# A change to a kernel

A Trainium2 kernel in raw Bass. Each change is traced through the code before it is run; then its result is given, and at the end why.

## The inputs

From the reference program:

~~~python
D_MODEL = 1024
BATCH = 1
SEQ = 512
DEPTH = 1
DEC_BATCH = 1
DEC_SEQ = 64
PAST_LEN = 512
CHUNK = 64
HEAD_DIM = 64
A_HEADS = 8
A_KV_HEADS = 2
A_GROUP = A_HEADS // A_KV_HEADS
WINDOW = 128
WIN_CHUNKS = WINDOW // CHUNK
B_HEADS = 4
D_FF = 2816
ROPE_THETA = 10000.0
RMS_EPS = 1e-6
Q_BLOCK = 128
A_Q_COLS = A_HEADS * HEAD_DIM
A_KV_COLS = A_KV_HEADS * HEAD_DIM
B_QK_COLS = 2 * B_HEADS * HEAD_DIM
B_V_COLS = B_HEADS * 2 * HEAD_DIM
IN_COLS = A_Q_COLS + 2 * A_KV_COLS + 2 * B_QK_COLS + B_V_COLS
MIX_WIDTH = A_Q_COLS + B_V_COLS
SCALE = HEAD_DIM ** -0.5
NEG = -1e30
kernel_name = "hybrid_swa_sink_diff_attn_macaron_step"
~~~

The reference program's inputs, by name, type and shape:

~~~text
x_prompt: float32 [1, 512, 1024]
x_sample: float32 [1, 64, 1024]
cache_a_k: float32 [1, 1, 128, 2, 64]
cache_a_v: float32 [1, 1, 128, 2, 64]
cache_b_k: float32 [1, 1, 512, 8, 64]
cache_b_v: float32 [1, 1, 512, 4, 128]
ffn1_norm: float32 [1, 1024]
ffn1_w_gate: float32 [1, 1024, 2816]
ffn1_w_up: float32 [1, 1024, 2816]
ffn1_w_down: float32 [1, 2816, 1024]
mix_norm: float32 [1, 1024]
w_in: float32 [1, 1024, 2304]
attn_sinks: float32 [1, 8]
lambda_q1: float32 [1, 64]
lambda_k1: float32 [1, 64]
lambda_q2: float32 [1, 64]
lambda_k2: float32 [1, 64]
subln_norm: float32 [1, 128]
w_out: float32 [1, 1024, 1024]
ffn2_norm: float32 [1, 1024]
ffn2_w_gate: float32 [1, 1024, 2816]
ffn2_w_up: float32 [1, 1024, 2816]
ffn2_w_down: float32 [1, 2816, 1024]
final_norm: float32 [1024]
~~~

## The kernel

This version passes the check below. Parts that the changes do not touch are left out, as marked.

~~~python
import concourse.bass as bass
import numpy as np
from concourse import mybir
from contextlib import ExitStack
FP32 = mybir.dt.float32
FP32R = mybir.dt.float32r
ALU = mybir.AluOpType
ACT = mybir.ActivationFunctionType
AX = mybir.AxisListType
P = 128
D_MODEL, D_FF = 1024, 2816
SEQ, DEC = 512, 64
TOK = SEQ + DEC
HALF = TOK // 2
CHUNK, HEAD = 64, 64
PAST, A_PAST = 512, 128
KD = D_MODEL // P
KF = D_FF // P
CHUNK_F = KF // 2
PLAIN = 4
KH = KD // 2
PAIRS = 4
B_HEADS = 4
SEQ_TILES = SEQ // P
TOK_TILES = SEQ_TILES + 1
V_COLS = 640
V_HALF = V_COLS // 2
V_K = KD // 2
RAW_SLOTS = 3
RAW_WIDTH = 2 * KD * P
PART = KH * P
PARTS = 7
EPS = 1e-6
NEG = -1e30
SCALE = HEAD ** -0.5
LAM_INIT = 0.2
BANK = 512
TILES = ["ka", "qa0", "qa1", "qa2", "qa3"] + [f"{n}b{h}" for h in range(B_HEADS) for n in "kq"]
FILL_START, FILL_A, FILL_B, LEAD = 3, (2, 2, 2, 2.5), (3.2, 3.2, 3.2, 3.2), 2
V_BLOCKS = 4
def make_counts():
    loads, groups, units, split_after = {}, {}, {}, []
    at = [0, 0, 0]
    def place(key, n_groups, n_units):
        loads[key], groups[key], units[key] = at
        at[0] += 1
        at[1] += n_groups
        at[2] += n_units
        split_after.append(at[1])
    for ffn in range(2):
# ... lines 51 to 67 left out
LOAD, GROUP, UNIT, SPLIT_AFTER = make_counts()
FFN1_UNITS = UNIT[("v", 0)]
SPLIT_X, SPLIT_Y, SPLIT_Z = 0, 2176, 1024
def split_base(key):
    kind = key[0]
    if kind == "qk" and key[1] == len(TILES) - 1:
        return SPLIT_Z
    return (SPLIT_X, SPLIT_Y)[key[-1] % 2]
# ... lines 76 to 78 left out
        _, ffn, f, part = key
# ... lines 80 to 83 left out
        _, ffn, c, d = key
# ... lines 85 to 93 left out
    return UNIT[("out", d - 2)] + 1 if d >= 2 else UNIT[("qk", len(TILES) - 3 + d)] + 1
GENERIC = [("v", c) for c in range(V_BLOCKS)] + [("qk", b) for b in range(len(TILES))]
GENERIC += [("out", d) for d in range(KD)] + [("gu", 1, 0, 0), ("gu", 1, 0, 1)]
def two_on(key):
    return GENERIC[GENERIC.index(key) + 2]
def block_width(key):
    if key[0] == "v":
        return V_K * V_HALF
    return CHUNK_F * P if key[0] == "dn" else KD * P
WARM_UP = 12
Y_GP = 2
def make_schedule():
    units, rounds = [], []
    for t in range(PAIRS):
        units += [("A", t, 0), ("A", t, 1), ("As", t, 0)]
    for h in range(B_HEADS):
        units += [("Bs", h, 0)] + [("B", h, i) for i in range(SEQ_TILES)] + [("L", h, 0)]
    events, done, owed, ended = [], [0], [0], [False]
    steps = (len(TILES) + 1) * KD - 1
    def step():
        heads = sum(e[0] == "L" for e in events)
        if done[0] >= min(steps, len(TILES) * KD + PAIRS + heads):
            return False
        events.append(("k", done[0] // KD, done[0] % KD))
        done[0] += 1
        return True
    def fill(n):
        owed[0] += n
        if events[-1][0] != "k" and ended[0]:
            ended[0] = False
            return
        while owed[0] >= 1 and step():
            owed[0] -= 1
            if done[0] % KD == 0:
                ended[0] = True
                break
    def score(n):
        kind, t, _ = units[n]
        last = TILES.index(f"qa{t}" if kind[0] == "A" else f"qb{t}")
        while done[0] < (last + 1) * KD + LEAD and step():
            owed[0] = max(owed[0] - 1, 0)
        events.append(("S", n))
# ... lines 136 to 146 left out
        for part in range(parts):
# ... lines 148 to 172 left out
UNITS, ROUNDS, EVENTS = make_schedule()
def leaves_after(n, part):
    kind, _, i = UNITS[n]
    return kind[1:] == "s" or (kind == "A" and i == 1 and part == 1) or (kind == "B" and i == SEQ_TILES - 1)
def hybrid_step(nc, a, o):
    stack = ExitStack()
    with stack:
        def sb(name, shape, dt=FP32, where=stack):
            return where.enter_context(nc.sbuf_tensor(name, shape, dt))
        def sem(name):
            return stack.enter_context(nc.semaphore(name))
# ... lines 184 to 187 left out
        rrow = sb("rrow", [P, TOK])
        sq = sb("sq", [P, TOK])
        ssq = sb("ssq", [P, TOK])
        ones = sb("ones", [P, P])
        eps = sb("eps", [P, 1])
        gains = sb("gains", [P, 4, KD])
        with ExitStack() as ffn_mem:
            c_hi = sb("c_hi", [P, KH, PARTS, HALF], FP32R, ffn_mem)
            c_lo = sb("c_lo", [P, KH, PARTS, HALF], FP32R, ffn_mem)
            h_hi = sb("h_hi", [P, CHUNK_F, TOK], FP32R, ffn_mem)
            h_lo = sb("h_lo", [P, CHUNK_F, TOK], FP32R, ffn_mem)
            comb = sb("comb", [P, 2 * KH, HALF], FP32, ffn_mem)
            gate = sb("gate", [P, TOK], FP32, ffn_mem)
            up = sb("up", [P, TOK], FP32, ffn_mem)
            snap_g = sb("snap_g", [P, 2, 2, HALF], FP32, ffn_mem)
            snap_u = sb("snap_u", [P, 2, HALF], FP32, ffn_mem)
        w_sum = comb[:].rearrange("p c n -> p (c n)")[:, 0:4 * PART].rearrange("p (s n) -> p s n", s=4)
        X_AT = CHUNK_F - KD
        with ExitStack() as att_mem:
            def am(name, shape, dt=FP32):
                return sb(name, shape, dt, att_mem)
            u_hi = am("u_hi", [P, KD, TOK], FP32R)
            u_lo = am("u_lo", [P, KD, TOK], FP32R)
            mix_hi = am("mix_hi", [P, KD, TOK], FP32R)
            k_all_b = am("k_all_b", [P, B_HEADS, PAST + DEC])
            k_b = am("k_b", [P, 2, SEQ])
            v_new = am("v_new", [P, TOK_TILES, V_COLS])
            v_past_b = am("v_past_b", [P, SEQ_TILES, BANK])
            probs = am("probs", [P, 2, 2 * BANK])
            trig = am("trig", [P, 2, TOK])
            q_a = am("q_a", [P, 2, SEQ])
            q_b = am("q_b", [P, 2, SEQ])
            probs_t = am("probs_t", [P, 2, BANK])
            ident = am("ident", [P, P])
            mix_lo = am("mix_lo", [P, KD, TOK], FP32R)
            o_b = am("o_b", [P, 2, TOK_TILES, P])
            sq_o = am("sq_o", [P, TOK_TILES, P])
            k_a = am("k_a", [P, SEQ])
            q_diag = am("q_diag", [P, 2, P])
            k_all_a = am("k_all_a", [P, A_PAST + DEC])
            v_past_a = am("v_past_a", [P, P])
            small = am("small", [P, 16 + 4 + 1 + 4 * HEAD])
            ident2 = am("ident2", [P, DEC])
            diag = am("diag", [P, DEC])
            st = am("st", [P, 2, 8, 4])
# ... lines 233 to 240 left out
        acc = stack.enter_context(nc.psum_tensor("acc", [P, 8, BANK], FP32))
        NORM_BANK, FINAL_BANK = 6, 0
# ... lines 243 to 251 left out
        comb_ready = sem("comb_ready")
        chi_ready = sem("chi_ready")
        c_ready = sem("c_ready")
# ... lines 255 to 259 left out
        ssq_zero = sem("ssq_zero")
        sq_ready = sem("sq_ready")
        ssq_added = sem("ssq_added")
        uhi_ready = sem("uhi_ready")
        u_ready = sem("u_ready")
# ... lines 265 to 311 left out
        def norms_u(phase):
            return KD * phase
        T_BANK, O_BANK = 6, 7
        V_BANK = [0, 1, 2, 3, 7]
        V_SUM_BANK, TOK_SUM_BANK = 4, 6
        A_BANK, B_BANK, C_BANK = (0, 4), (1, 5), (2, 6)
        PRODUCTS = ((A_BANK, 0), (C_BANK, 3), (A_BANK, 4), (B_BANK, 1), (A_BANK, 5), (C_BANK, 2), (A_BANK, 6))
        P1, P5, P6, P2, P7, P3, P4 = range(PARTS)
        def side(f):
            return (f - PLAIN if f < CHUNK_F else f - CHUNK_F) % 2
        def pairs_before(ffn, f):
            return (KF - PLAIN) * ffn + f - PLAIN
        def down_bank(d):
            return 4 + 2 * (d % 2)
        def sums_free(ffn, f):
            if f == PLAIN:
                return UNIT[("gu", ffn, PLAIN - 1, 0)] + 1, UNIT[("gu", ffn, PLAIN - 1, 1)] + 1
            if f == CHUNK_F:
                return UNIT[("dn", ffn, 0, KD - 2)] + 1, UNIT[("dn", ffn, 0, KD - 1)] + 1
            former = UNIT[("st", ffn, f - 1)]
            return former + P2 + 1, former + P3 + 1
        def first_of_chunk(f):
            return f in (PLAIN, CHUNK_F)
        def last_of_chunk(f):
            return f % CHUNK_F == CHUNK_F - 1
        def part_cols(n):
            return slice(n * PART, (n + 1) * PART)
        def tile_bank(b):
            return T_BANK if b == 1 else 0
        def tile_users(b):
            name = TILES[b]
            return [n for n, u in enumerate(UNITS) if u[0] != "L" and (
                name == "ka" and u[0][0] == "A" or name == f"qa{u[1]}" and u[0][0] == "A"
                or name[1] == "b" and int(name[2]) == u[1] and u[0][0] == "B")]
# ... lines 346 to 356 left out
        def wait_outputs_left(pe, n):
            if UNITS[n][0][0] == "A":
                pe.wait_ge(mix_ready, mix_count[n])
            else:
                pe.wait_ge(o_copied, copy_count[n])
        def mix_tile(n):
            return UNITS[n][1] + (PAIRS if UNITS[n][0] == "L" else 0)
        def pair(n):
            return 2 + 2 * (order_at[n] % 2)
        def wait_scores_banks(pe, n):
            if order_at[n] < 2:
                return
            former = bank_order[order_at[n] - 2]
            if UNITS[former][0] == "L":
                pe.wait_ge(mix_ready, mix_count[former])
            else:
                pe.wait_ge(exp_done, score_at[former] + 1)
        @block.sync
        def _(sp):
            def load_block(key, src, width):
                at = LOAD[key]
                if at >= RAW_SLOTS:
                    sp.wait_ge(split_ready, SPLIT_AFTER[at - RAW_SLOTS])
                sp.dma_start(raw[at % RAW_SLOTS][:, 0:width], src).then_inc(raw_in[at % RAW_SLOTS], 16)
            def load_gate_up(ffn, f, part):
                load_block(("gu", ffn, f, part), a[("w1gu", "w2gu")[ffn]][f, :, part, :], KD * P)
# ... lines 383 to 453 left out
        def _(pe):
            def block_ready(key):
                pe.wait_ge(split_ready, GROUP[key] + 1)
            def feature_products(bank, base, k_in_block, hi, lo, k, first, last, token_halves=(0, 1)):
                col = base + k_in_block * P
                for n, (w_part, x_part) in enumerate(((w_hi, hi), (w_hi, lo), (w_lo, hi))):
                    for t in token_halves:
                        m = nc.tensor.matmul(acc[:, bank + t, 0:HALF], w_part[:, col:col + P],
                                             x_part[:, k, t * HALF:(t + 1) * HALF],
                                             start=first and n == 0, stop=last and n == 2)
                return m
            def norm_sums(norm, bank):
                pe.wait_ge(ssq_added, KD * (norm + 1))
                for t in range(2):
                    m = nc.tensor.matmul(acc[:, bank + t, 0:HALF], ones[:], ssq[:, t * HALF:(t + 1) * HALF],
                                         start=True, stop=True)
                m.then_inc(sum_done, 1)
            def gate_up_block(ffn, f, part):
# ... lines 472 to 474 left out
                if f >= 2:
                    pe.wait_ge((g_out, u_out)[part], KF * ffn + f - 1)
                elif ffn and f == 0:
                    pe.wait_ge(res_ready, 2 * KD - 1 + part)
                elif f == 1 and part == 1:
                    pe.wait_ge(rms_done, NORMS_BEFORE[ffn] + 1)
                for k in range(KD):
                    if f == 0 and part == 0:
                        pe.wait_ge(u_ready, norms_u(2 * ffn) + k + 1)
                    if f == 0 and part == 1 and k == 2:
                        norm_sums(2 * ffn, NORM_BANK)
                    m = feature_products(bank, split_base(key), k, h_hi, h_lo, X_AT + k, k == 0, k == KD - 1)
                m.then_inc(block_used, 1)
            def wait_pair_banks(ffn, f, n):
                if n not in (P1, P5, P2):
                    return
                if f in (PLAIN, PLAIN + 1):
                    pe.wait_ge(u_out, KF * ffn + f - 1)
                elif f == CHUNK_F + 1:
# ... lines 494 to 500 left out
            def pair_products(ffn, f):
                group = GROUP[("st", ffn, f)]
                snaps = 4 * pairs_before(ffn, f)
                for n, (banks, c) in enumerate(PRODUCTS):
                    pe.wait_ge(split_ready, group + {P1: 2, P5: 1, P6: 1, P2: 2, P7: 3, P3: 3, P4: 4}[n])
                    wait_pair_banks(ffn, f, n)
                    if n in (P6, P7, P3, P4):
                        pe.wait_ge(snapped, snaps + {P6: 1, P3: 2, P7: 3, P4: 4}[n])
                    for k in range(KH):
                        if f == PLAIN:
                            pe.wait_ge(c_ready, KH * ffn + k + 1)
                        col = n * PART + k * P
                        for e, (w_part, x_part) in enumerate(((w_hi, c_hi), (w_hi, c_lo), (w_lo, c_hi))):
# ... lines 514 to 517 left out
            def wait_down_bank(ffn, c, d):
                last = CHUNK_F * (c + 1) - 1
                if d == 0:
                    pe.wait_ge(c21_out, pairs_before(ffn, last - 1) + 1)
                if d < 2:
                    pe.wait_ge(g_out, KF * ffn + last)
                elif c == 0:
                    pe.wait_ge(half_added, KD * ffn + d - 1)
                else:
                    pe.wait_ge(res_ready, DOWNS_BEFORE[ffn] + d - 1)
            def down_block(ffn, c, d):
                key = ("dn", ffn, c, d)
                block_ready(key)
                wait_down_bank(ffn, c, d)
                for k in range(CHUNK_F):
                    if d == 0:
                        pe.wait_ge(h_ready, KF * ffn + CHUNK_F * c + k + 1)
                    m = feature_products(down_bank(d), split_base(key), k, h_hi, h_lo, k, k == 0, k == CHUNK_F - 1)
                m.then_inc(block_used, 1)
            def ffn(ffn_no):
                for f in range(KF):
                    if f < PLAIN:
                        gate_up_block(ffn_no, f, 0)
                        gate_up_block(ffn_no, f, 1)
                    else:
                        pair_products(ffn_no, f)
                    if last_of_chunk(f):
                        c = f // CHUNK_F
                        for d in range(KD - (1 if ffn_no and c else 0)):
                            down_block(ffn_no, c, d)
            def last_down_block():
                key = ("dn", 1, 1, KD - 1)
                block_ready(key)
                wait_down_bank(1, 1, KD - 1)
                for t in range(2):
                    for k in range(CHUNK_F):
                        if t == 1 and k == 6:
                            final_sums(0)
                        m = feature_products(down_bank(KD - 1), split_base(key), k, h_hi, h_lo, k, k == 0,
                                             k == CHUNK_F - 1, (t,))
                    m.then_inc(last_half, 1)
                final_sums(1)
            def final_sums(t):
                bank = FINAL_BANK + t
                tok = slice(t * HALF, (t + 1) * HALF)
                if t == 0:
                    pe.wait_ge(ssq_added, KD * 4 - 1)
                nc.tensor.matmul(acc[:, bank, 0:HALF], ones[:], ssq[:, tok], start=True, stop=False)
                pe.wait_ge(last_sq, t + 1)
                nc.tensor.matmul(acc[:, bank, 0:HALF], ones[:], sq[:, tok], start=False, stop=True).then_inc(sum_done, 1)
# ... lines 568 to 694 left out
            def heads_back(n):
                h = UNITS[n][1]
                wait_scores_banks(pe, n)
                pe.wait_ge(ob_ready, h + 1)
                bank = pair(n)
                for tt in range(SEQ_TILES):
                    nc.tensor.transpose(acc[:, bank, tt * P:(tt + 1) * P], o_b[:, h % 2, tt, :], ident[:])
                nc.tensor.transpose(acc[:, bank + 1, 0:DEC], o_b[0:DEC, h % 2, SEQ_TILES, :],
                                    ident[0:DEC, 0:DEC]).then_inc(ob_turned, 1)
# ... lines 704 to 750 left out
        def _(act):
            def hi_cols(cols, src, key, n_used):
                act.wait_ge(raw_in[LOAD[key] % RAW_SLOTS], 16 * (LOAD[key] // RAW_SLOTS + 1))
                if n_used:
                    act.wait_ge(block_used, n_used)
                nc.scalar.activation(cols, src, ACT.Copy).then_inc(hi_ready, 1)
            def hi_block(key):
                base, width = split_base(key), block_width(key)
                hi_cols(w_hi[:, base:base + width], raw[LOAD[key] % RAW_SLOTS][:, 0:width], key, split_free(key))
            def hi_sums(ffn, f, half):
                act.wait_ge(sum_ready, 4 * pairs_before(ffn, f) + 3 + half)
                first = (P5, P7)[half]
                if f == CHUNK_F or f == PLAIN:
                    act.wait_ge(block_used, sums_free(ffn, f)[half])
                else:
                    act.wait_ge(block_used, UNIT[("st", ffn, f - 1)] + (P6, P3)[half] + 1)
                nc.scalar.activation(w_hi[:, first * PART:(first + 2) * PART].rearrange("p (s n) -> p s n", s=2),
                                     w_sum[:, 2 * half:2 * half + 2, :], ACT.Copy).then_inc(hi_ready, 1)
            def hi_a1(ffn, f):
                key = ("st", ffn, f)
                n_used = sums_free(ffn, f)[0]
                hi_cols(w_hi[:].rearrange("p (s n) -> p s n", s=PARTS)[:, P1:P2 + 1:P2 - P1, :],
                        raw[LOAD[key] % RAW_SLOTS][:, 0:2 * PART].rearrange("p (s n) -> p s n", s=2), key, n_used)
            def hi_a22(ffn, f):
                key = ("st", ffn, f)
                n_used = sums_free(ffn, f)[1] if first_of_chunk(f) else UNIT[("st", ffn, f - 1)] + PARTS
                hi_cols(w_hi[:, part_cols(P4)], raw[LOAD[key] % RAW_SLOTS][:, 3 * PART:4 * PART], key, n_used)
            def square(d):
                if d >= 2:
                    act.wait_ge(ssq_added, d - 1)
                nc.scalar.activation((sq, up)[d % 2][:], res[:, d, :], ACT.Square).then_inc(sq_ready, 1)
            def rms(count, bank):
                act.wait_ge(sum_done, count + 1)
                nc.scalar.activation(rrow[:, :].rearrange("p (t n) -> p t n", t=2), acc[:, bank:bank + 2, 0:HALF],
                                     ACT.Sqrt, scale=1.0 / D_MODEL, bias=eps[:, 0:1]).then_inc(rms_done, 1)
            def u_hi_part(norm, d):
                nc.scalar.activation((u_hi[:, d, :] if norm == 1 else h_hi[:, X_AT + d, :]), res[:, d, :], ACT.Copy,
                                     scale=gains[:, norm, d:d + 1]).then_inc(uhi_ready, 1)
            act.wait_ge(gains_in, 16)
            act.wait_ge(set_up, 2)
# ... lines 791 to 799 left out
                square(d)
            def silu(ffn_no, f):
                act.wait_ge(g_out, KF * ffn_no + f + 1)
                nc.scalar.activation(gate[:], gate[:], ACT.Silu).then_inc(silu_done, 1)
            def hidden_hi(ffn_no, f):
                act.wait_ge(h_full, KF * ffn_no + f + 1)
                nc.scalar.activation(h_hi[:, f % CHUNK_F, :], up[:], ACT.Copy).then_inc(hhi_ready, 1)
            def comb_hi(ffn_no, j):
                act.wait_ge(comb_ready, KH * ffn_no + j + 1)
                nc.scalar.activation(c_hi[:, j, 0, :], comb[:, 0, :], ACT.Copy)
                nc.scalar.activation(c_hi[:, j, 1:PARTS, :], comb[:, 2:PARTS + 1, :], ACT.Copy).then_inc(chi_ready, 1)
            def plain_gate_up(ffn_no, f):
                if f + 1 < PLAIN:
                    hi_block(("gu", ffn_no, f + 1, 0))
                if f == 0:
                    rms(NORMS_BEFORE[ffn_no], NORM_BANK)
                silu(ffn_no, f)
                if ffn_no and f == 0:
                    act.wait_ge(k_stored[B_HEADS - 1], 16)
                    act.wait_ge(bs_stored, 16)
                comb_hi(ffn_no, f)
                if f + 1 < PLAIN:
                    hi_block(("gu", ffn_no, f + 1, 1))
                    hidden_hi(ffn_no, f)
                else:
                    hi_sums(ffn_no, PLAIN, 0)
                    hi_a1(ffn_no, PLAIN)
            def snap(to, ffn_no, f, n):
                act.wait_ge(block_used, UNIT[("st", ffn_no, f)] + n + 1)
                nc.scalar.activation(to, acc[:, PRODUCTS[n][0][side(f)], 0:HALF], ACT.Copy).then_inc(snapped, 1)
            def take_c21(ffn_no, f):
                act.wait_ge(block_used, UNIT[("st", ffn_no, f)] + PARTS)
                act.wait_ge(h_ready, KF * ffn_no + f)
                nc.scalar.activation(up[:, 0:HALF], acc[:, A_BANK[side(f)], 0:HALF], ACT.Copy).then_inc(c21_out, 1)
            def pair_period(ffn_no, f):
                first, last = first_of_chunk(f), last_of_chunk(f)
# ... lines 836 to 857 left out
                else:
# ... lines 859 to 861 left out
                    hi_block(("dn", ffn_no, f // CHUNK_F, 1))
            def residual_next(norm, d, count):
                act.wait_ge(res_ready, count + d + 1)
                act.wait_ge(ssq_added, KD * norm + d)
                if norm < 3:
                    u_hi_part(norm, d)
                nc.scalar.activation(sq[:], res[:, d, :], ACT.Square).then_inc(sq_ready, 1)
            def ffn(ffn_no):
                for f in range(KF):
# ... lines 871 to 976 left out
            def root(n):
                h = UNITS[n][1]
                act.wait_ge(ss_ready, h + 1)
                nc.scalar.activation(ss_o[:, 1, h % 2, 0:TOK_TILES], ss_o[:, 0, h % 2, 0:TOK_TILES], ACT.Sqrt,
                                     scale=1.0 / P, bias=eps[:, 0:1]).then_inc(ss_root, 1)
            def mix_hi_b(n):
                h = UNITS[n][1]
                act.wait_ge(ob_turned, h + 1)
                act.wait_ge(coef_ready, 1)
                bank = pair(n)
                nc.scalar.activation(mix_hi[:, PAIRS + h, 0:SEQ], acc[:, bank, :], ACT.Copy, scale=lam[:, 6:7])
                nc.scalar.activation(mix_hi[:, PAIRS + h, SEQ:TOK], acc[:, bank + 1, 0:DEC], ACT.Copy,
                                     scale=lam[:, 6:7]).then_inc(mixhi_ready, 1)
# ... lines 990 to 1020 left out
        def _(dve):
            chain = [0]
            def then(ins):
                chain[0] += 1
                ins.then_inc(dv, 1)
                dve.wait_ge(dv, chain[0])
            def lo_cols(cols, src, hi, group):
                dve.wait_ge(hi_ready, group + 1)
                return nc.vector.tensor_tensor(cols, src, hi.bitcast(FP32), ALU.subtract).then_inc(split_ready, 1)
            def lo_block(key):
                base, width = split_base(key), block_width(key)
                lo_cols(w_lo[:, base:base + width], raw[LOAD[key] % RAW_SLOTS][:, 0:width],
                        w_hi[:, base:base + width], GROUP[key])
            def lo_sums(ffn, f, half):
                cols = slice((P5, P7)[half] * PART, ((P5, P7)[half] + 2) * PART)
                lo_cols(w_lo[:, cols], w_sum[:, 2 * half:2 * half + 2, :].rearrange("p s n -> p (s n)"), w_hi[:, cols],
                        GROUP[("st", ffn, f)] + 2 * half)
            def lo_a1(ffn, f):
                key = ("st", ffn, f)
                parts = slice(P1, P2 + 1, P2 - P1)
                lo_cols(w_lo[:].rearrange("p (s n) -> p s n", s=PARTS)[:, parts, :],
                        raw[LOAD[key] % RAW_SLOTS][:, 0:2 * PART].rearrange("p (s n) -> p s n", s=2),
                        w_hi[:].rearrange("p (s n) -> p s n", s=PARTS)[:, parts, :], GROUP[key] + 1)
            def lo_a22(ffn, f):
                key = ("st", ffn, f)
                lo_cols(w_lo[:, part_cols(P4)], raw[LOAD[key] % RAW_SLOTS][:, 3 * PART:4 * PART],
                        w_hi[:, part_cols(P4)], GROUP[key] + 3)
            def weight_sums(ffn, f):
                key = ("st", ffn, f)
                made = 4 * pairs_before(ffn, f)
                dve.wait_ge(raw_in[LOAD[key] % RAW_SLOTS], 16 * (LOAD[key] // RAW_SLOTS + 1))
                if f == PLAIN:
                    dve.wait_ge(c_ready, KH * (ffn + 1))
                else:
                    dve.wait_ge(split_ready, GROUP[("st", ffn, f - 1)] + 3)
                a11, a12, a21, a22 = (raw[LOAD[key] % RAW_SLOTS][:, n * PART:(n + 1) * PART] for n in range(4))
                s1, s2, s3, s4 = (w_sum[:, n, :] for n in range(4))
                nc.vector.tensor_tensor(s1, a21, a22, ALU.add).then_inc(sum_ready, 1)
                nc.vector.tensor_tensor(s3, a11, a21, ALU.subtract).then_inc(sum_ready, 1)
                dve.wait_ge(sum_ready, made + 1)
                nc.vector.tensor_tensor(s2, s1, a11, ALU.subtract).then_inc(sum_ready, 1)
                dve.wait_ge(sum_ready, made + 3)
                nc.vector.tensor_tensor(s4, a12, s2, ALU.subtract).then_inc(sum_ready, 1)
            def u_lo_part(norm, d):
                hi, lo = (u_hi[:, d, :], u_lo[:, d, :]) if norm == 1 else (h_hi[:, X_AT + d, :], h_lo[:, X_AT + d, :])
                nc.vector.scalar_tensor_tensor(out=lo, in0=res[:, d, :], scalar=gains[:, norm, d:d + 1],
                                               in1=hi.bitcast(FP32), op0=ALU.mult,
                                               op1=ALU.subtract).then_inc(u_ready, 1)
            nc.vector.memset(ones[:], 1.0).then_inc(set_up, 1)
            nc.vector.memset(eps[:], EPS).then_inc(set_up, 1)
            dve.wait_ge(gains_in, 16)
            for d in range(KD):
                dve.wait_ge(uhi_ready, d + 1)
                u_lo_part(0, d)
                if d == 0 or d == KD - 1:
                    lo_block(("gu", 0, 0, min(d, 1)))
            def halves(t):
                return t.rearrange("p (t n) -> p t n", t=2)
            def gate_out(ffn_no, f):
                dve.wait_ge(block_used, UNIT[("gu", ffn_no, f, 0)] + 1)
                bank = 4 * (f % 2)
                nc.vector.tensor_tensor(halves(gate[:, :]), acc[:, bank:bank + 2, 0:HALF], halves(rrow[:, :]),
                                        ALU.mult).then_inc(g_out, 1)
            def up_out(ffn_no, f):
                dve.wait_ge(block_used, UNIT[("gu", ffn_no, f, 1)] + 1)
                if f:
                    dve.wait_ge(h_ready, KF * ffn_no + f)
                bank = 4 * (f % 2) + 2
                nc.vector.tensor_tensor(halves(up[:, :]), acc[:, bank:bank + 2, 0:HALF], halves(rrow[:, :]),
                                        ALU.mult).then_inc(u_out, 1)
            def hidden(ffn_no, f):
                dve.wait_ge(u_out, KF * ffn_no + f + 1)
                dve.wait_ge(silu_done, KF * ffn_no + f + 1)
                if f >= PLAIN:
                    dve.wait_ge(c21_out, pairs_before(ffn_no, f) + 1)
                nc.vector.tensor_tensor(up[:], up[:], gate[:], ALU.mult).then_inc(h_full, 1)
            def hidden_lo(ffn_no, f):
                dve.wait_ge(h_full, KF * ffn_no + f + 1)
                dve.wait_ge(hhi_ready, KF * ffn_no + f + 1)
                nc.vector.tensor_tensor(h_lo[:, f % CHUNK_F, :], up[:], h_hi[:, f % CHUNK_F, :].bitcast(FP32),
                                        ALU.subtract).then_inc(h_ready, 1)
            def combine(ffn_no, j):
                if ffn_no or j:
                    dve.wait_ge(c_ready, KH * ffn_no + j)
                for e in range(2):
                    m = nc.vector.scalar_tensor_tensor(out=comb[:, 2 * e:2 * e + 2, :].rearrange("p c n -> p (c n)"),
                                                       in0=res[:, j + KH * e, :],
                                                       scalar=gains[:, 2 * ffn_no, j + KH * e:j + KH * e + 1],
                                                       in1=rrow[:], op0=ALU.mult, op1=ALU.mult)
                then(m)
                then(nc.vector.tensor_tensor(comb[:, 4:7:2, :], comb[:, 1:4:2, :], comb[:, 0:2, :], ALU.subtract))
                then(nc.vector.tensor_tensor(comb[:, 5, :], comb[:, 3, :], comb[:, 4, :], ALU.subtract))
                nc.vector.tensor_tensor(comb[:, 7, :], comb[:, 2, :], comb[:, 5, :], ALU.subtract).then_inc(comb_ready, 1)
            def combine_lo(ffn_no, j):
                dve.wait_ge(chi_ready, KH * ffn_no + j + 1)
                dve.wait_ge(comb_ready, KH * ffn_no + j + 1)
                nc.vector.tensor_tensor(c_lo[:, j, 0, :], comb[:, 0, :], c_hi[:, j, 0, :].bitcast(FP32), ALU.subtract)
                nc.vector.tensor_tensor(c_lo[:, j, 1:PARTS, :], comb[:, 2:PARTS + 1, :],
                                        c_hi[:, j, 1:PARTS, :].bitcast(FP32), ALU.subtract).then_inc(c_ready, 1)
            def plain_gate_up(ffn_no, f):
                if f + 1 < PLAIN:
                    lo_block(("gu", ffn_no, f + 1, 0))
                if f == 0:
                    dve.wait_ge(rms_done, NORMS_BEFORE[ffn_no] + 1)
                    nc.vector.reciprocal(rrow[:], rrow[:]).then_inc(r_ready, 1)
                    dve.wait_ge(r_ready, NORMS_BEFORE[ffn_no] + 1)
                gate_out(ffn_no, f)
                combine(ffn_no, f)
                if f + 1 < PLAIN:
                    up_out(ffn_no, f)
                    lo_block(("gu", ffn_no, f + 1, 1))
                    hidden(ffn_no, f)
                    combine_lo(ffn_no, f)
                    hidden_lo(ffn_no, f)
                else:
                    combine_lo(ffn_no, f)
                    weight_sums(ffn_no, PLAIN)
                    lo_sums(ffn_no, PLAIN, 0)
                    lo_a1(ffn_no, PLAIN)
            def take_c22(ffn_no, f):
                dve.wait_ge(snapped, 4 * pairs_before(ffn_no, f) + 4)
                dve.wait_ge(h_ready, KF * ffn_no + f)
                nc.vector.tensor_tensor(up[:, HALF:TOK], snap_u[:, 0, :], snap_u[:, 1, :], ALU.add).then_inc(u_out, 1)
            def take_c1(ffn_no, f):
                dve.wait_ge(block_used, UNIT[("st", ffn_no, f)] + P3 + 1)
                dve.wait_ge(h_full, KF * ffn_no + f)
                bank = B_BANK[side(f)]
                nc.vector.tensor_tensor(halves(gate[:, :]), acc[:, bank:bank + 2, 0:HALF], snap_g[:, f % 2],
                                        ALU.add).then_inc(g_out, 1)
            def pair_period(ffn_no, f):
                first, last = first_of_chunk(f), last_of_chunk(f)
# ... lines 1152 to 1172 left out
                else:
                    hidden(ffn_no, f)
                    hidden_lo(ffn_no, f)
                    lo_block(("dn", ffn_no, f // CHUNK_F, 1))
            def next_u(norm, d):
                dve.wait_ge(uhi_ready, norms_u(norm) + d + 1)
                u_lo_part(norm, d)
            def ffn(ffn_no):
# ... lines 1181 to 1237 left out
            def take_projection(b):
                dve.wait_ge(block_used, UNIT[("qk", b)] + 1)
                if b == 0:
                    dve.wait_ge(trig_ready, 2)
                else:
                    dve.wait_ge(rope_done, b)
                src = acc[:, tile_bank(b):tile_bank(b) + 2, 0:HALF]
                nc.vector.stream_shuffle(halves(turned[:, :]), src,
                                         [(i + 16) % 32 for i in range(32)]).then_inc(turn_done, 1)
                nc.vector.tensor_tensor(halves(rope_x[:, :]), src, halves(trig[:, 0, :]),
                                        ALU.mult).then_inc(x_out, 1)
# ... lines 1249 to 1330 left out
            def head_squares(n):
                t = UNITS[n][1]
                dve.wait_ge(o_squared, 2 * t + 2)
                nc.vector.tensor_reduce(ss_o[:, 0, t % 2, 0:TOK_TILES], sq_o[:], AX.X,
                                        ALU.add).then_inc(ss_ready, 1)
            def head_norm(n):
                h = UNITS[n][1]
                head_squares(n)
                dve.wait_ge(ss_root, h + 1)
                then(nc.vector.reciprocal(ss_o[:, 2, h % 2, 0:TOK_TILES], ss_o[:, 1, h % 2, 0:TOK_TILES]))
                for tt in range(TOK_TILES):
                    m = nc.vector.tensor_scalar(o_b[:, h % 2, tt, :], o_b[:, h % 2, tt, :],
                                                ss_o[:, 2, h % 2, tt:tt + 1], None, ALU.mult)
                m.then_inc(ob_ready, 1)
            def heads_back(n):
                h = UNITS[n][1]
                bank = pair(n)
                dve.wait_ge(mixhi_ready, h + 1)
                nc.vector.scalar_tensor_tensor(out=mix_lo[:, PAIRS + h, 0:SEQ], in0=acc[:, bank, :], scalar=lam[:, 6:7],
                                               in1=mix_hi[:, PAIRS + h, 0:SEQ].bitcast(FP32), op0=ALU.mult,
                                               op1=ALU.subtract)
                nc.vector.scalar_tensor_tensor(out=mix_lo[:, PAIRS + h, SEQ:TOK], in0=acc[:, bank + 1, 0:DEC],
                                               scalar=lam[:, 6:7], in1=mix_hi[:, PAIRS + h, SEQ:TOK].bitcast(FP32),
                                               op0=ALU.mult, op1=ALU.subtract).then_inc(mix_ready, 1)
            for event in EVENTS:
                if event[0] == "k" and event[2] == KD - 1 and event[1] < len(TILES):
# ... lines 1357 to 1370 left out
            for d in range(KD):
# ... lines 1372 to 1374 left out
                nc.vector.tensor_tensor(halves(res[:, d, :]), acc[:, bank:bank + 2, 0:HALF], halves(res[:, d, :]),
                                        ALU.add).then_inc(res_ready, 1)
                next_u(2, d)
            dve.wait_ge(bs_stored, 16)
# ... lines 1379 to 1381 left out
            for t in range(2):
                tok = slice(t * HALF, (t + 1) * HALF)
                dve.wait_ge(last_half, t + 1)
                nc.vector.scalar_tensor_tensor(out=res[:, KD - 1, tok], in0=acc[:, down_bank(KD - 1) + t, 0:HALF], scalar=0.5,
                                               in1=res[:, KD - 1, tok], op0=ALU.mult, op1=ALU.add).then_inc(res_ready, 1)
                dve.wait_ge(rms_done, NORMS_BEFORE[1] + 2 + t)
                nc.vector.reciprocal(rrow[:, tok], rrow[:, tok]).then_inc(final_r, 1)
# ... lines 1389 to 1394 left out
        @block.gpsimd
        def _(gp):
            steps = [0]
            def then(ins):
                steps[0] += 1
                ins.then_inc(gp_step, 1)
                gp.wait_ge(gp_step, steps[0])
            def clear_sums(norm):
                nc.gpsimd.memset(ssq[:], 0.0).then_inc(ssq_zero, 1)
                gp.wait_ge(ssq_zero, norm + 1)
            def sums(norm):
                gp.wait_ge(sum_done, SUMS_BEFORE[norm])
                clear_sums(norm)
                with gp.Fori(0, KD - 1 if norm == 3 else KD) as d:
                    gp.wait_ge(sq_ready, KD * norm + d + 1)
                    gp.wait_ge(ssq_added, KD * norm + d)
                    nc.gpsimd.tensor_tensor(ssq[:], ssq[:], sq[:], ALU.add).then_inc(ssq_added, 1)
            clear_sums(0)
            with gp.Fori(0, KD // 2) as i:
                for j in range(2):
                    gp.wait_ge(sq_ready, 2 * i + j + 1)
                    gp.wait_ge(ssq_added, 2 * i + j)
                    nc.gpsimd.tensor_tensor(ssq[:], ssq[:], (sq, up)[j][:], ALU.add).then_inc(ssq_added, 1)
            sums(1)
            gp.wait_ge(block_used, FFN1_UNITS)
            nc.gpsimd.memset(q_diag[:], 0.0).then_inc(zeroed, 1)
            gp.wait_ge(r_ready, 3)
            gp.wait_ge(consts_in, 48)
            for c in range(2):
                nc.gpsimd.tensor_tensor(trig[:, c, :], trig[:, c, :], rrow[:], ALU.mult).then_inc(trig_ready, 1)
            gp.wait_ge(trig_ready, 2)
            gp.wait_ge(zeroed, 1)
            for b, name in enumerate(TILES):
                gp.wait_ge(turn_done, b + 1)
                then(nc.gpsimd.tensor_tensor(turned[:], turned[:], trig[:, 1, :], ALU.mult))
                gp.wait_ge(x_out, b + 1)
                if name == "ka":
                    nc.gpsimd.tensor_tensor(k_a[:], rope_x[:, 0:SEQ], turned[:, 0:SEQ], ALU.add)
                    m = nc.gpsimd.tensor_tensor(k_all_a[:, A_PAST:A_PAST + DEC], rope_x[:, SEQ:TOK],
                                                turned[:, SEQ:TOK], ALU.add)
                else:
# ... lines 1436 to 1438 left out
                    if former:
                        gp.wait_ge(scores_done, max(score_at[n] for n in former) + 1)
                    if name[0] == "k":
                        if int(name[2]) >= 2:
                            gp.wait_ge(k_stored[int(name[2]) - 2], 16)
                        nc.gpsimd.tensor_tensor(k_b[:, slot, :], rope_x[:, 0:SEQ], turned[:, 0:SEQ], ALU.add)
                        m = nc.gpsimd.tensor_tensor(k_all_b[:, int(name[2]), PAST:PAST + DEC], rope_x[:, SEQ:TOK],
                                                    turned[:, SEQ:TOK], ALU.add)
                    else:
# ... lines 1448 to 1451 left out
                        if before:
                            gp.wait_ge(scores_done, max(score_at[n] for n in before) + 1)
                        for e in range(2):
                            rows = slice(HEAD * e, HEAD * e + HEAD)
# ... lines 1456 to 1459 left out
                m.then_inc(rope_done, 1)
                gp.wait_ge(rope_done, b + 1)
            sums(2)
            sums(3)
            gp.wait_ge(y_scaled, Y_GP)
            for part in range(2):
                gp.wait_ge(final_r, part + 1)
                tok = slice(part * HALF, (part + 1) * HALF)
                for d in range(Y_GP):
                    nc.gpsimd.tensor_tensor(res[:, d, tok], (gate, up)[d][:, tok], rrow[:, tok],
                                            ALU.mult).then_inc(y_gp, 1)
KV_STORES = 16 * 7
NORMS_BEFORE = (0, 3)
SUMS_BEFORE = (0, 1, 3, 4)
DOWNS_BEFORE = (0, 2 * KD)
last_round = {u: r for r, (u, _) in enumerate(ROUNDS)}
units_bs = [n for n, u in enumerate(UNITS) if u[0] == "Bs"]
HEAD_ORDER = np.concatenate([np.arange(0, 16), np.arange(32, 48), np.arange(16, 32), np.arange(48, 64)])
def kernel(**inputs):
# ... lines 1479 to 1482 left out
    def tiled(w, cols):
        k, n = w.shape
        return w.reshape(k // P, P, n // cols, cols).transpose(2, 1, 0, 3).reshape(n // cols, P, -1)
    def gate_up(g, u):
        return np.stack([tiled(g, P), tiled(u, P)], axis=2)
    def down(w):
        return tiled(w, P).reshape(KD, P, 2, -1)
    def per_partition(v):
        return v.reshape(-1, P).T
# ... lines 1492 to 1496 left out
    def head_cols(w, heads):
        return np.concatenate([w[:, h * HEAD + HEAD_ORDER] for h in heads], axis=1)
# ... lines 1499 to 1507 left out
    def keys(c, heads):
        c = c[:, :, HEAD_ORDER]
        return c.transpose(1, 2, 0).reshape(heads // 2, P, -1)
# ... lines 1511 to 1513 left out
    dims = np.tile(HEAD_ORDER, 2)
# ... lines 1515 to 1518 left out
    sink_s = np.concatenate([np.tile(sinks[0:4], (HEAD, 1)), np.tile(sinks[4:8], (HEAD, 1))], axis=0)
    lam = np.concatenate([x[n][0] for n in ("lambda_q1", "lambda_k1", "lambda_q2", "lambda_k2")])[None]
    small = np.concatenate([np.tile(sink_p, (P, 1)), sink_s, x["subln_norm"][0][:, None], np.tile(lam, (P, 1))], axis=1)
# ... lines 1522 to 1540 left out
    a = {k: nc.dram_tensor(f"in_{k}", v.shape, mybir.dt.from_np(v.dtype), kind="ExternalInput").ap()
         for k, v in arrays.items()}
    o = {k: nc.dram_tensor(f"out_{k}", s, FP32, kind="ExternalOutput").ap() for k, s in outs.items()}
# ... lines 1544 to 1547 left out
    def keys_back(k, heads):
        return k.reshape(heads, HEAD, -1)[:, back].transpose(2, 0, 1)
# ... lines 1550 to 1559 left out
~~~

## The check

Each version is built for the chip and then run in the instruction-level simulator with its race detector on. The run must end, and the outputs must be finite and agree with the reference within bounds. A version can fail by a data race, a semaphore race, a deadlock, NaN or inf, wrong values, a read of memory that it has not written, or a refusal by the build. The simulator fills memory that was never written with NaN and refuses most reads of bytes that still belong to an earlier tile.

## Change 1, to the kernel above

~~~diff
--- before.py
+++ after.py
@@ -17,7 +17,7 @@
 KD = D_MODEL // P
 KF = D_FF // P
 CHUNK_F = KF // 2
-PLAIN = 4
+PLAIN = 5
 KH = KD // 2
 PAIRS = 4
 B_HEADS = 4
@@ -30,6 +30,8 @@
 RAW_WIDTH = 2 * KD * P
 PART = KH * P
 PARTS = 7
+X_AT = PLAIN - 1
+H_SLOTS = max(CHUNK_F, X_AT + KD)
 EPS = 1e-6
 NEG = -1e30
 SCALE = HEAD ** -0.5
@@ -100,7 +102,7 @@
     if key[0] == "v":
         return V_K * V_HALF
     return CHUNK_F * P if key[0] == "dn" else KD * P
-WARM_UP = 12
+WARM_UP = 44
 Y_GP = 2
 def make_schedule():
     units, rounds = [], []
@@ -194,15 +196,15 @@
         with ExitStack() as ffn_mem:
             c_hi = sb("c_hi", [P, KH, PARTS, HALF], FP32R, ffn_mem)
             c_lo = sb("c_lo", [P, KH, PARTS, HALF], FP32R, ffn_mem)
-            h_hi = sb("h_hi", [P, CHUNK_F, TOK], FP32R, ffn_mem)
-            h_lo = sb("h_lo", [P, CHUNK_F, TOK], FP32R, ffn_mem)
-            comb = sb("comb", [P, 2 * KH, HALF], FP32, ffn_mem)
+            h_hi = sb("h_hi", [P, H_SLOTS, TOK], FP32R, ffn_mem)
+            h_lo = sb("h_lo", [P, H_SLOTS, TOK], FP32R, ffn_mem)
+            comb = sb("comb", [P, 2, 2 * KH, HALF], FP32, ffn_mem)
             gate = sb("gate", [P, TOK], FP32, ffn_mem)
             up = sb("up", [P, TOK], FP32, ffn_mem)
-            snap_g = sb("snap_g", [P, 2, 2, HALF], FP32, ffn_mem)
-            snap_u = sb("snap_u", [P, 2, HALF], FP32, ffn_mem)
-        w_sum = comb[:].rearrange("p c n -> p (c n)")[:, 0:4 * PART].rearrange("p (s n) -> p s n", s=4)
-        X_AT = CHUNK_F - KD
+        snaps = comb[:, 1]
+        snap_g = snaps[:, 0:4, :].rearrange("p (b t) n -> p b t n", b=2)
+        snap_u = snaps[:, 4:6, :]
+        w_sum = comb[:, 0].rearrange("p c n -> p (c n)")[:, 0:4 * PART].rearrange("p (s n) -> p s n", s=4)
         with ExitStack() as att_mem:
             def am(name, shape, dt=FP32):
                 return sb(name, shape, dt, att_mem)
@@ -219,8 +221,8 @@
             q_b = am("q_b", [P, 2, SEQ])
             probs_t = am("probs_t", [P, 2, BANK])
             ident = am("ident", [P, P])
+            o_b = am("o_b", [P, 2, TOK_TILES, P])
             mix_lo = am("mix_lo", [P, KD, TOK], FP32R)
-            o_b = am("o_b", [P, 2, TOK_TILES, P])
             sq_o = am("sq_o", [P, TOK_TILES, P])
             k_a = am("k_a", [P, SEQ])
             q_diag = am("q_diag", [P, 2, P])
@@ -318,7 +320,7 @@
         PRODUCTS = ((A_BANK, 0), (C_BANK, 3), (A_BANK, 4), (B_BANK, 1), (A_BANK, 5), (C_BANK, 2), (A_BANK, 6))
         P1, P5, P6, P2, P7, P3, P4 = range(PARTS)
         def side(f):
-            return (f - PLAIN if f < CHUNK_F else f - CHUNK_F) % 2
+            return (f if f < CHUNK_F else f - CHUNK_F) % 2
         def pairs_before(ffn, f):
             return (KF - PLAIN) * ffn + f - PLAIN
         def down_bank(d):
@@ -481,7 +483,7 @@
                 for k in range(KD):
                     if f == 0 and part == 0:
                         pe.wait_ge(u_ready, norms_u(2 * ffn) + k + 1)
-                    if f == 0 and part == 1 and k == 2:
+                    if f == 0 and part == 1 - ffn and k == KD - 2:
                         norm_sums(2 * ffn, NORM_BANK)
                     m = feature_products(bank, split_base(key), k, h_hi, h_lo, X_AT + k, k == 0, k == KD - 1)
                 m.then_inc(block_used, 1)
@@ -806,20 +808,25 @@
                 nc.scalar.activation(h_hi[:, f % CHUNK_F, :], up[:], ACT.Copy).then_inc(hhi_ready, 1)
             def comb_hi(ffn_no, j):
                 act.wait_ge(comb_ready, KH * ffn_no + j + 1)
-                nc.scalar.activation(c_hi[:, j, 0, :], comb[:, 0, :], ACT.Copy)
-                nc.scalar.activation(c_hi[:, j, 1:PARTS, :], comb[:, 2:PARTS + 1, :], ACT.Copy).then_inc(chi_ready, 1)
+                b = comb[:, j % 2]
+                nc.scalar.activation(c_hi[:, j, 0, :], b[:, 0, :], ACT.Copy)
+                nc.scalar.activation(c_hi[:, j, 1:PARTS, :], b[:, 2:PARTS + 1, :], ACT.Copy).then_inc(chi_ready, 1)
             def plain_gate_up(ffn_no, f):
                 if f + 1 < PLAIN:
                     hi_block(("gu", ffn_no, f + 1, 0))
                 if f == 0:
                     rms(NORMS_BEFORE[ffn_no], NORM_BANK)
+                    if ffn_no == 0:
+                        hi_block(("gu", ffn_no, 1, 1))
                 silu(ffn_no, f)
                 if ffn_no and f == 0:
                     act.wait_ge(k_stored[B_HEADS - 1], 16)
                     act.wait_ge(bs_stored, 16)
-                comb_hi(ffn_no, f)
+                if f < KH:
+                    comb_hi(ffn_no, f)
                 if f + 1 < PLAIN:
-                    hi_block(("gu", ffn_no, f + 1, 1))
+                    if ffn_no or f:
+                        hi_block(("gu", ffn_no, f + 1, 1))
                     hidden_hi(ffn_no, f)
                 else:
                     hi_sums(ffn_no, PLAIN, 0)
@@ -1074,6 +1081,13 @@
                 u_lo_part(0, d)
                 if d == 0 or d == KD - 1:
                     lo_block(("gu", 0, 0, min(d, 1)))
+                if d == KH:
+                    dve.wait_ge(sq_ready, 2)
+                    nc.vector.tensor_tensor(ssq[:], sq[:], up[:], ALU.add).then_inc(ssq_added, 2)
+            for d in range(2, KD):
+                dve.wait_ge(sq_ready, d + 1)
+                dve.wait_ge(ssq_added, d)
+                nc.vector.tensor_tensor(ssq[:], ssq[:], (sq, up)[d % 2][:], ALU.add).then_inc(ssq_added, 1)
             def halves(t):
                 return t.rearrange("p (t n) -> p t n", t=2)
             def gate_out(ffn_no, f):
@@ -1100,22 +1114,24 @@
                 nc.vector.tensor_tensor(h_lo[:, f % CHUNK_F, :], up[:], h_hi[:, f % CHUNK_F, :].bitcast(FP32),
                                         ALU.subtract).then_inc(h_ready, 1)
             def combine(ffn_no, j):
-                if ffn_no or j:
-                    dve.wait_ge(c_ready, KH * ffn_no + j)
+                b = comb[:, j % 2]
+                if j > 1 or ffn_no:
+                    dve.wait_ge(c_ready, KH * ffn_no + max(j - 1, 0))
                 for e in range(2):
-                    m = nc.vector.scalar_tensor_tensor(out=comb[:, 2 * e:2 * e + 2, :].rearrange("p c n -> p (c n)"),
+                    m = nc.vector.scalar_tensor_tensor(out=b[:, 2 * e:2 * e + 2, :].rearrange("p c n -> p (c n)"),
                                                        in0=res[:, j + KH * e, :],
                                                        scalar=gains[:, 2 * ffn_no, j + KH * e:j + KH * e + 1],
                                                        in1=rrow[:], op0=ALU.mult, op1=ALU.mult)
                 then(m)
-                then(nc.vector.tensor_tensor(comb[:, 4:7:2, :], comb[:, 1:4:2, :], comb[:, 0:2, :], ALU.subtract))
-                then(nc.vector.tensor_tensor(comb[:, 5, :], comb[:, 3, :], comb[:, 4, :], ALU.subtract))
-                nc.vector.tensor_tensor(comb[:, 7, :], comb[:, 2, :], comb[:, 5, :], ALU.subtract).then_inc(comb_ready, 1)
+                then(nc.vector.tensor_tensor(b[:, 4:7:2, :], b[:, 1:4:2, :], b[:, 0:2, :], ALU.subtract))
+                then(nc.vector.tensor_tensor(b[:, 5, :], b[:, 3, :], b[:, 4, :], ALU.subtract))
+                nc.vector.tensor_tensor(b[:, 7, :], b[:, 2, :], b[:, 5, :], ALU.subtract).then_inc(comb_ready, 1)
             def combine_lo(ffn_no, j):
+                b = comb[:, j % 2]
                 dve.wait_ge(chi_ready, KH * ffn_no + j + 1)
                 dve.wait_ge(comb_ready, KH * ffn_no + j + 1)
-                nc.vector.tensor_tensor(c_lo[:, j, 0, :], comb[:, 0, :], c_hi[:, j, 0, :].bitcast(FP32), ALU.subtract)
-                nc.vector.tensor_tensor(c_lo[:, j, 1:PARTS, :], comb[:, 2:PARTS + 1, :],
+                nc.vector.tensor_tensor(c_lo[:, j, 0, :], b[:, 0, :], c_hi[:, j, 0, :].bitcast(FP32), ALU.subtract)
+                nc.vector.tensor_tensor(c_lo[:, j, 1:PARTS, :], b[:, 2:PARTS + 1, :],
                                         c_hi[:, j, 1:PARTS, :].bitcast(FP32), ALU.subtract).then_inc(c_ready, 1)
             def plain_gate_up(ffn_no, f):
                 if f + 1 < PLAIN:
@@ -1123,17 +1139,28 @@
                 if f == 0:
                     dve.wait_ge(rms_done, NORMS_BEFORE[ffn_no] + 1)
                     nc.vector.reciprocal(rrow[:], rrow[:]).then_inc(r_ready, 1)
+                    if ffn_no == 0:
+                        lo_block(("gu", ffn_no, 1, 1))
                     dve.wait_ge(r_ready, NORMS_BEFORE[ffn_no] + 1)
-                gate_out(ffn_no, f)
-                combine(ffn_no, f)
+                else:
+                    hidden_lo(ffn_no, f - 1)
                 if f + 1 < PLAIN:
+                    gate_out(ffn_no, f)
+                    if f < KH:
+                        combine(ffn_no, f)
+                    if f:
+                        combine_lo(ffn_no, f - 1)
                     up_out(ffn_no, f)
-                    lo_block(("gu", ffn_no, f + 1, 1))
+                    if ffn_no or f:
+                        lo_block(("gu", ffn_no, f + 1, 1))
                     hidden(ffn_no, f)
-                    combine_lo(ffn_no, f)
-                    hidden_lo(ffn_no, f)
-                else:
-                    combine_lo(ffn_no, f)
+                else:
+                    if f < KH:
+                        combine(ffn_no, f)
+                    combine_lo(ffn_no, f - 1)
+                    if f < KH:
+                        combine_lo(ffn_no, f)
+                    gate_out(ffn_no, f)
                     weight_sums(ffn_no, PLAIN)
                     lo_sums(ffn_no, PLAIN, 0)
                     lo_a1(ffn_no, PLAIN)
@@ -1401,20 +1428,14 @@
                 gp.wait_ge(gp_step, steps[0])
             def clear_sums(norm):
                 nc.gpsimd.memset(ssq[:], 0.0).then_inc(ssq_zero, 1)
-                gp.wait_ge(ssq_zero, norm + 1)
+                gp.wait_ge(ssq_zero, norm)
             def sums(norm):
                 gp.wait_ge(sum_done, SUMS_BEFORE[norm])
                 clear_sums(norm)
-                with gp.Fori(0, KD - 1 if norm == 3 else KD) as d:
+                for d in range(KD - 1 if norm == 3 else KD):
                     gp.wait_ge(sq_ready, KD * norm + d + 1)
                     gp.wait_ge(ssq_added, KD * norm + d)
                     nc.gpsimd.tensor_tensor(ssq[:], ssq[:], sq[:], ALU.add).then_inc(ssq_added, 1)
-            clear_sums(0)
-            with gp.Fori(0, KD // 2) as i:
-                for j in range(2):
-                    gp.wait_ge(sq_ready, 2 * i + j + 1)
-                    gp.wait_ge(ssq_added, 2 * i + j)
-                    nc.gpsimd.tensor_tensor(ssq[:], ssq[:], (sq, up)[j][:], ALU.add).then_inc(ssq_added, 1)
             sums(1)
             gp.wait_ge(block_used, FFN1_UNITS)
             nc.gpsimd.memset(q_diag[:], 0.0).then_inc(zeroed, 1)
~~~

### Trace

**Step 1, the hunks in order.**
- `PLAIN` 4→5; `X_AT = PLAIN - 1` = 4; `H_SLOTS` = max(11, 12) = 12.
- `WARM_UP` 12→44.
- `h_hi`, `h_lo` get 12 slots; `comb` gets two buffers; `snap_g`, `snap_u` become views of `comb[:, 1]`, `w_sum` of `comb[:, 0]`.
- `o_b` placed before `mix_lo`.
- `side(f)` = f % 2 below `CHUNK_F`.
- `norm_sums` at k = 6, in part 1 (ffn 0) or part 0 (ffn 1).
- ACT: `comb_hi` by parity, only f < 4; ffn 0 block (1,1) split before `silu`.
- DVE: squares of norm 0 added into `ssq`, one `then_inc(ssq_added, 2)`.
- DVE: `combine`/`combine_lo` by parity, wait one trip looser; `plain_gate_up` reordered, `hidden_lo` one trip late.
- GPSIMD: norm 0 clear and sums removed, `ssq_zero` threshold lowered, Fori unrolled.

**Step 2, layout in bytes per partition from the shared base.** FFN: `c_hi` 0–32256, `c_lo` –64512, `h_hi` –92160, `h_lo` –119808, `comb` –138240, `gate` –140544, `up` –142848. The end was 135936. Attention: `u_hi`, `u_lo`, `mix_hi` –55296, `k_all_b` –64512, `k_b` –68608, `v_new` –81408, `v_past_b` –89600, `probs` –97792, `trig` –102400, `q_a` –106496, `q_b` –110592, `probs_t` –114688, `ident` –115200, `o_b` –120320, `mix_lo` –138752, `sq_o` –141312, `k_a` –143360, `q_diag` –144384, then `k_all_a` and the rest, past 147540. Attention already sets the peak, so it does not grow.

**Step 3, does norm 2's x land on live `mix_lo`?** x slots 4..11 are 73728–92160 in `h_hi` and 101376–119808 in `h_lo`. `mix_lo` starts at 120320. The swap leaves `o_b` under `h_lo`; its last readers are the transposes with `ob_turned`, then `mixhi_ready`, `mix_ready`, and the output products that precede `next_u(2, d)`. The high part covers a subset of the `v_new` bytes formerly covered (from 71424), plus more of `probs`, whose consumers precede the head outputs.

**Step 4, what do the longer `comb`, `gate`, `up` touch?** `comb` and `gate` cover `mix_lo`; ffn 1's `gate_out` waits for `block_used` of a unit after all output blocks. `sq_o` is read by DVE's own reduce, and DVE then waits for `ss_root`, which ACT raises after waiting for that reduce's `ss_ready`. `up` now covers 141312–142848, part of `k_a`. `k_a` is written after `gp.wait_ge(block_used, FFN1_UNITS)`, past ffn 0. Its matmul readers precede the output projection. A DRAM store of `k_a` and its wait (`KV_STORES`) are in left-out lines. This stays open; `v_new` has the same need in the passing version, but which stores its wait covers is not printed. Inputs loaded early into `k_all_a`, `v_past_a` and `small` start at 144384, beyond `up`.

**Step 5, hidden slots against x.** f = 0..3 write slots 0..3, below `X_AT` = 4. Slot 4 is written for f = 4 after `up_out` waits for the last plain block, hence after x's last read. Slot 11 is used only by x. Closed.

**Step 6, `comb` parity.** combine(0) writes buffer 0; combine(1) buffer 1; combine(2) returns to 0 and waits `c_ready` ≥ 1, set by combine_lo(0), which itself waited `chi_ready` ≥ 1. combine(3) waits ≥ 2, issued in trip 2. In trip 4 there is no combine, and combine_lo(3) gives `c_ready` = 4. For ffn 1, j = 0 and 1 wait ≥ 4, j = 2 waits ≥ 5. `w_sum` needs 2048 of 2304 elements and `weight_sums` waits `c_ready` ≥ 4(ffn+1). A snap into buffer 1 follows `block_used` of a pair product, and PE waited `c_ready` through k = 3. The PE local named `snaps` shadows only inside `pair_products`.

**Step 7, does the new order deadlock?** Trip 0, ffn 0: ACT splits (1,0), does `rms`, splits (1,1) after `block_used` 2, then `silu`. DVE makes the matching low parts in that order, then gate, combine(0), up, hidden(0). ACT's `hidden_hi(0)` then runs. Trip 1: DVE low (2,0), `hidden_lo(0)`, gate, combine(1), combine_lo(0), up; ACT has `g_out` 2 and `comb_ready` 2 before split (2,1). `up_out(1)` needs `h_ready` ≥ 1, already supplied. Trip 4: `hidden_lo(3)`, combine_lo(3), gate_out(4), sums; ACT's `silu(4)` gets `g_out` 5, then `hi_sums` gets `sum_ready` 3. No cycle in these lines. `gate` is rewritten only after `hidden_lo` waited for `h_full`.

**Step 8, banks.** Plain f = 4 uses 0–3. Pair f = 5 has side 1, banks 4–6; its wait `u_out` ≥ 4 covers f = 3. f = 6 on side 0 waits ≥ 5, covering f = 4. f = 10 and 11 remain side 0, as before. The old formula would have put f = 5 on banks 0–2, so the edit is needed. `sums_free(PLAIN)` names gu 4 parts 0 and 1, matching columns 0–2048 and 2048–3072.

**Step 9, moved `norm_sums`.** In ffn 1 part 0 it waits `ssq_added` ≥ 24. Reaching 24 needs `residual_next(2, 7)`, which follows `res_ready` of the last output, so any output bank is evacuated. Those squares come before ACT's next `hi_block` wait on this PE block. In ffn 0 it waits ≥ 8 and DVE's sums need no PE result. f = 1 part 1 still waits `rms_done` before reusing bank 6.

**Step 10, `ssq`.** With the memset gone, the first writer is DVE's `sq + up` after `sq_ready` ≥ 2, fully initialising it. Then d = 2 waits `sq_ready` 3 and `ssq_added` 2; d = 7 waits 8 and 7, ending at 8. GPSIMD clears for norm 1 after `sum_done` ≥ 1, so its increments cannot meet DVE's waits. `ssq_zero` now counts 1, 2, 3, matching `norm`. ACT overwrites `sq` at d = 2 once `ssq_added` ≥ 1, and both first buffers are consumed by then.

**Step 11, ACT's preamble.** DVE's first sum needs `uhi_ready` ≥ 5; square(4) needs a DVE add after low block (0,0,1). If ACT issued square(2) before the fifth `u_hi_part`, both would stop. Lines 791–799 are left out, so this order cannot be decided.

**Step 12, increment by 2.** The Trainium skill's overview gives compute semaphores an increment of 1. It does not say that a builder refuses 2. The arithmetic tolerates the jump, leaving a residual risk of refusal.

**Step 13, weighing.** No printed line gives a certain failure. The open risks, by time, are the increment of 2, the preamble order and the `k_a` store under `up`. The riskiest new access visible is `h_lo` x up to 119808, closed by moving `o_b` ahead of `mix_lo`, which starts at 120320. The forecast is a pass.

Verdict before the run: it passes the check (chance of passing: 75 in 100).

### Result

The version passed the check.

## Why change 1 passed

A near version failed with a data race:

~~~text
RaceCondition: Single-core race (core 0)
WRITE(h_lo) without proper synchronization with prior op READ(mix_lo) which is PE instruction #4572, but this WRITE is only synchronized with PE instructions through #4569.
Prior Instruction I-5532 :  PE Matmult out=[dt.float32@acc_set+1024:[[4096, 128], [1, 288]]] in=[dt.float32r@mix_lo_set:[[4608, 128], [1, 288]], dt.float32r@w_hi_set+2176:[[3584, 128], [1, 128]]] start_tensor_calc=False stop_tensor_calc=False tile_size=(128, 128) tile_position=(0, 0) 
[cut]
~~~

From that version to this one:

~~~diff
--- before.py
+++ after.py
@@ -222,6 +222,6 @@
             probs_t = am("probs_t", [P, 2, BANK])
             ident = am("ident", [P, P])
+            o_b = am("o_b", [P, 2, TOK_TILES, P])
             mix_lo = am("mix_lo", [P, KD, TOK], FP32R)
-            o_b = am("o_b", [P, 2, TOK_TILES, P])
             sq_o = am("sq_o", [P, TOK_TILES, P])
             k_a = am("k_a", [P, SEQ])
~~~

The tightest place is the low half of norm 2's x. With `X_AT` = 4 and 12 slots, `h_lo` spans bytes 92160 to 119808 per partition, counting from the shared base. `u_lo_part` writes slots 4 to 11, from 101376 on. With `o_b` placed first, its 5120 bytes fill 115200 to 120320 and `mix_lo` starts at 120320, so x cannot reach it.

In the near version `mix_lo` starts at 115200, so x slots 10 and 11 (d = 6 and 7) lie exactly on `mix_lo` k = 0 and 1. DVE writes slot 10 in `next_u(2, d)` once output block 6 is added, while PE runs block 7, which reads `mix_lo` again from k = 0. The message fits: the write is ordered through PE #4569, and #4572 reads `mix_lo` at k = 0 with weights at `w_hi_set+2176`, the odd-key column base. Likely #4569 ends block 6 and #4572 is block 7's third matmul; the written slot is not named.

The kernel before the change had 11 slots and `h_lo` ended at 115200, exactly where `mix_lo` began. In the passing version x lies over `o_b` instead, whose transposes feed `mix_hi` and `mix_lo` before the output products that read them. The rule, from code and message: an engine may rewrite aliased bytes only behind a wait or an explicit drain that covers their last reader.

The trace in hindsight. The forecast was right. Step 3 decided it, and step 13 named the same line; neither worked out that the old order would put d = 6 and 7 on `mix_lo` k = 0 and 1.

Step 8's "2048–3072" is short: `hi_a22` also takes `sums_free(ffn, f)[1]` for P4, so that range runs to 3584.

The pass settles in the simulator the doubts of step 4 (`k_a` store under `up`), step 11 (preamble order) and step 12 (`then_inc(ssq_added, 2)` is accepted by the build). Steps 4 and 11 rested on left-out lines and said so. Step 7's "after `block_used` 2" and step 9's place of ACT's squares before its next `hi_block` also rest on left-out lines, unmarked. The chip was not run.

To carry over. When a change lengthens or shifts a buffer that shares bytes with another phase's buffers, add up both layouts in bytes, and for each overlap check that the writer's wait covers the last reader, including later loop blocks that read the old buffer again from its start.
